# A change to a kernel

A Trainium2 kernel in raw Bass. Each change is traced through the code before it is run; then its result is given, and at the end why.

## The inputs

From the reference program:

~~~python
D_MODEL = 1024
BATCH = 1
SEQ = 512
DEPTH = 1
MEM_LEN = 256
POOL_WINDOWS = (2, 4, 8, 16)
POOL_GROUPS = 4
POOL_GROUP_DIM = D_MODEL // 8
POOL_DIM = POOL_GROUPS * POOL_GROUP_DIM
MLA_HEADS = 8
QK_NOPE_DIM = 128
QK_ROPE_DIM = 64
V_HEAD_DIM = 128
Q_LORA_RANK = 384
KV_LORA_RANK = 256
MLA_V_DIM = MLA_HEADS * V_HEAD_DIM
ROPE_THETA = 10000.0
Q_BLOCK = 128
XATTN_HEADS = 4
XATTN_HEAD_DIM = 128
XATTN_DIM = XATTN_HEADS * XATTN_HEAD_DIM
N_BRANCHES = 3
IN_SPLIT_SIZES = (POOL_DIM, Q_LORA_RANK, KV_LORA_RANK, QK_ROPE_DIM, XATTN_DIM, N_BRANCHES * D_MODEL)
D_IN = sum(IN_SPLIT_SIZES)
N_GROUPS = 4
EXPERTS_PER_GROUP = 8
N_EXPERTS = N_GROUPS * EXPERTS_PER_GROUP
TOP_K = 2
D_EXPERT = D_MODEL // 4
MOE_BLOCK = 128
RMS_EPS = 1e-6
NEG_INF = -1e30
DEPTH_2 = 2
HEAD_DIM = 64
A_Q_HEADS = 8
A_KV_HEADS = 2
WINDOW = 128
B_HEADS = 8
WIN_ROWS = 8
WIN_COLS = 16
QCOLS = 16
KCOLS = QCOLS + WIN_COLS
C_Q_HEADS = 8
C_KV_HEADS = 2
A_Q = A_Q_HEADS * HEAD_DIM
BRANCH_WIDTH = A_Q
def setup_inputs(seed=0):
    out = dict(first_inputs(seed))
    for name, value in second_inputs(seed + 1).items():
        if name != "x":
            out[name + "_2"] = value
    return out
def setup_inputs(seed=0):
    import zlib
    import numpy as np
    out = dict(_drawn_inputs(seed))
    spreads = {}
    factors = {'gate_b': 3.481,
     'q_norm_g': 3.494,
     'mem_norm_g': 3.924,
     'b_router_group': 5.914,
     'b_router_expert': 4.364,
     'ffn1_norm_2': 4.73,
     'mix_norm_2': 8.0,
     'sink_a_2': 8.0,
     'rpb_b_2': 6.037,
     'qnorm_c_2': 8.0,
     'knorm_c_2': 8.0,
     'ffn2_norm_2': 4.974,
     'final_norm_2': 2.728}
    for name, (base, spread) in spreads.items():
        noise = np.random.default_rng([zlib.crc32(name.encode()), seed]).standard_normal(out[name].shape)
        drawn = base * np.exp(spread * noise) if base else spread * noise
        out[name] = __import__('jax').numpy.asarray(drawn.astype(out[name].dtype))
    for name, factor in factors.items():
        out[name] = (out[name] * factor).astype(out[name].dtype)
    return out
~~~

## The kernel

This version passes the check below. Parts that the changes do not touch are left out, as marked.

~~~python
import math
from contextlib import ExitStack, contextmanager
import numpy as np
import concourse.bass as bass
from concourse import mybir
F32 = mybir.dt.float32
F32R = mybir.dt.float32r
I32 = mybir.dt.int32
ALU = mybir.AluOpType
ACT = mybir.ActivationFunctionType
AX = mybir.AxisListType
P = 128
D = 1024
DC = D // P
SEQ = 512
META = 16
L = SEQ + META
MEM = 256
HALF = L // 2
BANK = 512
N_ACC = 4
EPS = 1e-6
# ... lines 23 to 27 left out
QUAD = 4
# ... lines 29 to 31 left out
for _g, _units in enumerate(GROUPS):
    PLAN += [(_kind, _g, _j) for _j in range(_units // 2) for _kind in (GATE, UP)][_g > 0:]
    PLAN += [(GATE, _g + 1, 0)] * (_g + 1 < len(GROUPS))
    PLAN += [(DOWN, _g, _j) for _j in range(DC // 2)]
PAIRS = len(PLAN)
# ... lines 37 to 42 stand in the diff
    return GROUPS[g] // 2 if kind == DOWN else QUAD
def unit_pair_of(number):
    _, g, j = PLAN[number % PAIRS]
    return UNIT_PAIRS * (number // PAIRS) + sum(GROUPS[:g]) // 2 + j
# ... lines 47 to 53 left out
EXPERTS = 32
# ... lines 55 to 68 left out
for _name, _n in (("ident", P), ("ones", P), ("pairs", P), ("rot64", P),
                  ("eps", 1), ("falling", PER_GROUP), ("invf", 1), ("causal", SEQ), ("rising", 16), ("rows_of", EXPERTS), ("spare_of", EXPERTS), ("steps", 25), ("count", P), ("ids", 16), ("w_row", 3), ("before", P), ("band", 416 + 400), ("near", P + META),
# ... lines 71 to 99 left out
    def next(self, name, k=1):
        self.n[name] = self.n.get(name, 0) + k
        return self.now(name)
# ... lines 103 to 112 left out
    def loop(self, eng, times, first=0, **per):
        per = {(("acc", int(k[3:])) if k.startswith("acc") else k): v for k, v in per.items()}
        assert per["panel"] % 2 == 0, "a loop's body takes panels from both slots alike"
        before = dict(self.n)
# ... lines 117 to 148 left out
E_COLS = PANEL * P
# ... lines 150 to 152 left out
    def __init__(self, M, scores, lo, hi, turns, values, scale, mode="plain", table=None, head=None,
                 opens=False, closes=False, to=None, sink=None):
        self.M, self.scores, self.lo, self.hi, self.turns, self.values = M, scores, lo, hi, turns, values
        self.scale, self.mode, self.table, self.head = scale, mode, table, head
# ... lines 157 to 161 left out
PRODUCTS = [Product(EDGE, True, 1, ("pool", 1)), Product(V_BANK, True, 0, ("pool", 2)), Product(EDGE, False, 2, ("dve", 1)),
            Product(W_BANK, False, 5, ("pool", 3)), Product(EDGE, False, 3, ("dve", 2)), Product(Q_BANK, False, 6, ("dve", 3)),
            Product(EDGE, False, 4, ("pool", 4))]
A11, S1, S2, A12, S3, S4, A22 = range(7)
# ... lines 166 to 176 left out
        self.wide, self.slots, self.stride, self.tiles, self.scale = wide, slots, stride, tiles, scale
# ... lines 178 to 188 left out
def build(nc, mem, x, meta, positions, tables, g1, g2, tab, w8, wp, wexp, y, rows_in, rows_out):
# ... lines 190 to 194 left out
    with ctx:
        X = sb("X", [P, DC, L])
        at = nc.sbuf_base
        h_hi = sb("h_hi", [P, DC, L], F32R)
        e_h_hi = nc.alloc_sbuf_tensor_at("e_h_hi", [P, 2 * W_COLS], F32, offset=at)
        at = nc.sbuf_base
        h_lo = sb("h_lo", [P, DC, L], F32R)
        e_h_lo = nc.alloc_sbuf_tensor_at("e_h_lo", [P, 2 * W_COLS], F32, offset=at)
        at = nc.sbuf_base
# ... lines 204 to 207 left out
        at = nc.sbuf_base
# ... lines 209 to 212 left out
        at = nc.sbuf_base
        merged = sb("merged", [P, DC, L])
# ... lines 215 to 217 left out
        at = nc.sbuf_base
# ... lines 219 to 222 left out
        at = nc.sbuf_base
        w_hi = sb("w_hi", [P, 2, PANEL * P], F32R)
        e_w_hi = nc.alloc_sbuf_tensor_at("e_w_hi", [P, W_COLS], F32, offset=at)
        at = nc.sbuf_base
# ... lines 227 to 229 left out
        at = nc.sbuf_base
# ... lines 231 to 236 left out
        at = nc.sbuf_base
# ... lines 238 to 241 left out
        at = nc.sbuf_base
# ... lines 243 to 246 left out
        at = nc.sbuf_base
# ... lines 248 to 250 left out
        at = nc.sbuf_base
# ... lines 252 to 263 left out
        share = sb("share", [P, 2 * 4])
        q_root = sb("q_root", [P, 2 * 17])
        nought = sb("nought", [P, 1])
        ps = ctx.enter_context(nc.psum_tensor("ps", [P, 2 * N_ACC, BANK], F32))
        def table(name):
            return const[:, COLUMNS[name][0]:COLUMNS[name][0] + COLUMNS[name][1]]
        ident, ones, pairs = table("ident"), table("ones"), table("pairs")
# ... lines 271 to 296 left out
        acc_full = [sem(f"acc_full{i}") for i in range(N_ACC)]
        acc_free = [sem(f"acc_free{i}") for i in range(N_ACC)]
        src_ready = sem("src_ready")
        squares = sem("squares")
        sums_ready = sem("sums_ready")
# ... lines 302 to 331 left out
        weighed = sem("weighed")
        joint_ready = sem("joint_ready")
# ... lines 334 to 351 left out
        v_scaled = sem("v_scaled")
        b_ready = sem("b_ready")
        picked_used = sem("picked_used")
        v_ready = sem("v_ready")
# ... lines 356 to 384 left out
        summed = sem("summed")
# ... lines 386 to 509 left out
        def stretch(tile, at, n=E_COLS):
# ... lines 511 to 514 left out
        e_w = [[[tile[:, W_COLS * i:W_COLS * (i + 1)] for i in range(PARTS)] for tile in (e_hid_hi, e_hid_lo)],
               [[stretch(merged, 0, W_COLS), stretch(merged, W_COLS, W_COLS), e_h_hi[:, 0:W_COLS]],
# ... lines 517 to 522 left out
        picked = [[stretch(merged, E_COLS * i) for i in range(4)], x_rows + x_cols[0:2]]
        indices = flat(cs[:, :, :]).bitcast(I32)
        row_index, weight_index = indices[:, 0:2 * STEPS], indices[:, 2 * STEPS:2 * STEPS + PARTS * OVERFLOW]
        past = p_all[:, 512:512 + 8 * (STEPS + 1)].rearrange("p (a n) -> p a n", a=8)
        in_step = p_all[:, 768:768 + 8 * STEPS].rearrange("p (a n) -> p a n", a=8)
# ... lines 528 to 533 stand in the diff
            return 3 * m + 1
        def out_place(n):
            return place(n) - (n == BASE_STEPS - 1)
        def o_out_place(m):
# ... lines 538 to 543 left out
        joint_sum = e_h_hi[:, 5 * L:5 * L + SEQ]
        joint_gain, joint_weight = s_all[:, 448:448 + DC], sinks[:, 0:DC]
        def last_squares(c):
            return e_h_lo[:, L * c:L * (c + 1)] if c < DC - 1 else e_h_hi[:, 4 * L:5 * L]
# ... lines 548 to 557 left out
        def pair_raw(p, i):
# ... lines 559 to 561 left out
            return flat((merged[:, 6:8, :], cs[:, :, :])[i // 2])[:, BLOCK * (i % 2):BLOCK * (i % 2) + w]
        def hi_at(p, i):
            w = P * deep_of(p)
            if i in (A11, S1, S2):
                return front_hi[:, BLOCK * i:BLOCK * i + w]
            return {A12: fourth_hi, S3: third_hi, S4: fifth_hi, A22: sixth_hi}[i][:, 0:w]
        def lo_at(p, i):
            w = P * deep_of(p)
            if i in (A11, S1, S2):
                return front_lo[:, BLOCK * i:BLOCK * i + w]
            return fourth_lo[:, 0:w] if i == A12 else back_lo[:, BLOCK * (i - S3):BLOCK * (i - S3) + w]
        def s_one_at(p):
            return merged[:, 5, 0:P * deep_of(p)]
        def s_bank(p, i):
            return ps[:, {S2: 5, S3: 6, S4: 7}[i], 0:P * deep_of(p)]
        def v_halves(m, first=False):
            src = e_h_hi if first else flat(merged[:, 1:5, :])
            return src[:, 0:8 * m].rearrange("p (a c) -> p a c", c=m)
# ... lines 580 to 608 left out
        def _(pe):
# ... lines 610 to 624 left out
            def high_then_low(b, n, weights, acts, low):
# ... lines 626 to 634 left out
                ins.then_inc(acc_full[b], 1)
            def product(b, n, weights, acts, ready=None):
# ... lines 637 to 644 left out
                ins.then_inc(acc_full[b], 1)
# ... lines 646 to 822 left out
            def out_proj(n):
                ready = (merged_ready, T.now("merged"))
                T.next("merged", DC)
                second = operand[0] is hid_hi
# ... lines 827 to 920 left out
            for t in range(4):
# ... lines 922 to 926 left out
                ins.then_inc(acc_full[t], 1)
# ... lines 928 to 934 left out
            ins.then_inc(acc_full[b], 1)
# ... lines 936 to 939 left out
            ins.then_inc(acc_full[b], 1)
# ... lines 941 to 1006 left out
            for b in range(N_ACC):
                pe.wait_ge(acc_free[b], T.n[("acc", b)] + 1)
            for b in range(N_ACC):
# ... lines 1010 to 1030 left out
                turn(n + 1)
                o_gate_up(m, 1)
            down(n + 1)
            o_turn(m)
            o_down(m)
# ... lines 1036 to 1055 stand in the diff
            pe.matmul(ps[:, 2 * b, :], ones, joint_sum, start=True, stop=True).then_inc(acc_full[b], 1)
            def unit_pair(number, n, first, behind):
                m = n // 2
                step = number // PAIRS
# ... lines 1060 to 1065 left out
                def begun(i):
                    if i == A11:
                        if first:
                            pe.wait_ge(acc_free[0], T.now(("acc", 0)) + 1)
                            pe.wait_ge(b_ready, 3 * QUAD * step + 9)
                        if number == 0:
                            pe.matmul(ps[:, W_BANK, 0:m], ident, const[:, 0:m], start=True, stop=True)
# ... lines 1073 to 1076 left out
                    if i == S1:
# ... lines 1078 to 1081 left out
                    if i == S2:
                        pe.wait_ge(w_begun, number + 1)
                    if i == S3:
                        pe.wait_ge(q_begun, number + 1)
                    if i == A22:
# ... lines 1087 to 1091 left out
                    by, count = PRODUCTS[i].low
                    if by == "pool":
                        pe.wait_ge(pair_lo_pool, 4 * number + count)
                    else:
                        pe.wait_ge(pair_lo_dve, 3 * number + count)
# ... lines 1097 to 1099 left out
                def ended(i):
                    third = {A11: 1, S1: 1, S2: 2, A12: 3, S3: 2, S4: 3, A22: 3}[i]
                    if late:
                        pe.wait_ge(hid_ready, made + third)
                    else:
                        pe.wait_ge(b_ready, 3 * QUAD * step + 9 + third)
# ... lines 1106 to 1116 left out
                if held:
                    begun(A11)
                    begun(S1)
                    ended(A11).then_inc(product_done, 1)
                    ended(S1).then_inc(product_done, 1)
                else:
                    begun(A11).then_inc(product_done, 1)
                    begun(S1).then_inc(product_done, 1)
# ... lines 1125 to 1131 left out
            def ffn(step, n=L):
                def norm():
                    pe.wait_ge(sums_ready, T.next("sums"))
# ... lines 1135 to 1142 left out
            def mixer(n, at, taken):
# ... lines 1144 to 1146 left out
                for kind in "abc":
                    if kind == "b":
                        with T.loop(pe, 2, **(PAIRED_LOOP if meta else CLOSING_LOOP)):
                            for c in range(2):
# ... lines 1151 to 1154 left out
                                pe.transpose(ps[:, 2 * b, 0:P], t32[:, 0, 0:P], ident).then_inc(acc_full[b], 1)
# ... lines 1156 to 1160 left out
                                ins.then_inc(acc_full[b], 1)
                                pe.wait_ge(q_ready, T.next("q"))
                                paired_attention(blocked_pairs(meta), BLOCKED_B)
                    else:
                        def head_sums():
                            pe.wait_ge(squares, T.next("squares"))
# ... lines 1167 to 1216 left out
        def _(act):
# ... lines 1218 to 1222 left out
            def full(b=None):
                b, k = T.acc(b)
                act.wait_ge(acc_full[b], k)
                return b, k
# ... lines 1227 to 1244 left out
            def attention(steps, kind, base=0):
                def exps(t):
# ... lines 1247 to 1252 left out
                    if s.mode == "plain":
                        act.activation(out, score_bank(t)[0:s.M, s.lo:s.hi], ACT.Exp, bias=top,
                                       scale=s.scale, accum_out=total).then_inc(acc_free[b], 1)
# ... lines 1256 to 1346 left out
            for c in range(DC):
                if c % 4 == 0:
                    act.wait_ge(x_in[c // 4], 16)
                act.activation(x_squares[:, SEQ * c:SEQ * (c + 1)], X[:, c, META:L], ACT.Square).then_inc(squares, 1)
                act.wait_ge(normed_chunk, T.next("normed"))
                act.activation(h_hi[:, c, 0:SEQ], t32[:, 2 * (c % 2), 0:SEQ], ACT.Copy).then_inc(normed_hi, 1)
# ... lines 1353 to 1356 left out
            for c in range(DC):
                act.activation(mem_squares[:, MEM * c:MEM * (c + 1)], mem_raw[:, MEM * c:MEM * (c + 1)], ACT.Square).then_inc(squares, 1)
            for c in range(DC):
                act.wait_ge(normed_chunk, T.next("normed"))
                act.activation(hid4_hi[:, MEM * c:MEM * (c + 1)], t32[:, 2 * (c % 2), 0:MEM], ACT.Copy).then_inc(normed_hi, 1)
# ... lines 1362 to 1376 left out
            act.wait_ge(src_ready, T.next("src"))
# ... lines 1378 to 1403 left out
            for d in range(DC):
# ... lines 1405 to 1410 left out
                act.activation(h_hi[:, d, 0:SEQ], t32[:, 2 * (d % 2), 0:SEQ], ACT.Copy).then_inc(normed_hi, 1)
            b, k = full()
            T.next("panel")
            act.activation(logits_turned, ps[0:N_GROUPS + EXPERTS, 2 * b, :], ACT.Copy).then_inc(acc_free[b], 1)
            b, k = full()
            act.activation(token_root, ps[:, 2 * b, 0:4], ACT.Sqrt, bias=table("eps"), scale=1.0 / D).then_inc(acc_free[b], 1)
            T.acc()
            act.wait_ge(root_inverse, 1)
            for t in range(4):
# ... lines 1420 to 1425 left out
                act.activation(h_rows[t], acc_flat(t), ACT.Copy, scale=token_root[:, t:t + 1]).then_inc(acc_free[t], 1)
                act.drain().then_inc(h_rows_ready, 1)
            T.acc()
            T.acc()
            def keep_rows(s):
# ... lines 1431 to 1433 left out
                act.activation(y_rows[s % 2], acc_flat(2), ACT.Copy).then_inc(y_row, 1)
# ... lines 1435 to 1448 left out
                    act.wait_ge(o_turned, m)
                act.activation(o_act, ps[:, 7, 0:2 * P], ACT.Silu).then_inc(o_silu, 1)
            keep_rows(out_place(2 * m + 1))
            keep_rows(o_out_place(m))
# ... lines 1453 to 1461 stand in the diff
            def pair_high(number, i):
                if i == A11:
                    act.wait_ge(pair_in[number % 2], 16 * (1 + number % 2) * (number // 2 + 1))
                elif i not in RAW:
                    act.wait_ge({S1: s_one, S2: s_two if opening(number) else s_four, S3: s_three, S4: s_four}[i], number + 1)
                if number:
                    act.wait_ge(product_done, 7 * (number - 1) + i + 1)
                src = s_one_at(number) if i == S1 else pair_raw(number, RAW[i]) if i in RAW else s_bank(number, i)
                act.activation(hi_at(number, i), src, ACT.Copy).then_inc(pair_hi, 1)
            def edge_copied(number, m):
                act.wait_ge(product_done, 7 * number + A11 + 1)
                if number:
                    act.wait_ge(corner_taken, 4 * (number - 1) + C11 + 1)
                act.activation(ps[:, W_BANK, 0:m], ps[:, bank_of(number, EDGE), 0:m], ACT.Copy).then_inc(w_begun, 1)
            def fifth_copied(number, m):
                act.wait_ge(product_done, 7 * number + S1 + 1)
                if number:
                    act.wait_ge(v_added, number)
                act.activation(fifth_product[:, 0:m], ps[:, V_BANK, 0:m], ACT.Copy).then_inc(fifth_kept, 1)
            def first_copy(number):
# ... lines 1482 to 1484 left out
                act.activation(s_bank(number, S2), pair_raw(number, RAW[A11]), ACT.Copy).then_inc(first_copied, 1)
            def hidden_high(number, part, m):
                u, (v, count) = unit_pair_of(number), VARIANTS[part]
# ... lines 1488 to 1493 left out
                act.activation(hidden(number, PLAN[number % PAIRS][2], v, count, m, False), flat(v_staged(m)[:, v + (v > 0):v + (v > 0) + count, :]),
                               ACT.Copy).then_inc(hid_hi_done, 1)
            def operand_high(k, m, v, at, count):
                act.wait_ge(v_ready, T.next("v"))
                first = at + (at > 0)
                act.activation(fast_hi[:, k, at * m:(at + count) * m], flat(v[:, first:first + count, :]), ACT.Copy).then_inc(v_hi, 1)
            def operand_highs(k, high, m, v):
                if high:
                    operand_high(k, m, v, 2, 2)
                    operand_high(k, m, v, 4, 3)
                else:
                    operand_high(k, m, v, 0, 2)
            def operand_begun(step, d, gain, n, v):
                k, high = divmod(d, 2)
                c = ORDER[d]
                if k:
                    act.wait_ge(b_ready, 3 * QUAD * step + 3 * k - 1 + high)
                x = X[:, c, L - n:L]
                act.activation(flat(v[:, 6:8, :] if high else v[:, 1:3, :]), x, ACT.Copy,
                               scale=gain[0][:, gain[1] + c:gain[1] + c + 1]).then_inc(v_scaled, 1)
            def operand_chunk(step, d, gain, n, v):
                operand_begun(step, d, gain, n, v)
                act.activation(chunk_squares(d, n), X[:, ORDER[d], L - n:L], ACT.Square).then_inc(x_squared, 1)
                operand_highs(d // 2, d % 2, n // 2, v)
            def projected_chunk(step, d, gain, n):
                b, count = full(d % 2)
# ... lines 1520 to 1522 left out
                act.wait_ge(acc_free[b], count + 1)
                operand_chunk(step, d, gain, n, v_halves(n // 2))
            def mixer_chunk(d, gain, n):
                x = X[:, d, L - n:L]
                act.activation(hid_hi[:, d, 0:n], x, ACT.Copy, scale=gain[0][:, gain[1] + d:gain[1] + d + 1]).then_inc(x_hi, 1)
# ... lines 1528 to 1531 left out
            def ffn(step, n=L, chunk=None, load_layer=None):
# ... lines 1533 to 1537 left out
                def chunk_squared(number, row):
# ... lines 1539 to 1541 left out
                    act.activation(chunk_squares(d, n), X[:, chunks_of(number)[row], L - n:L], ACT.Square).then_inc(x_squared, 1)
# ... lines 1543 to 1545 left out
                for i, (kind, g, j) in enumerate(PLAN):
# ... lines 1547 to 1556 left out
                    if first:
                        act.wait_ge(norm_full, step + 1)
                        src = ps[:, Q_BANK:Q_BANK + 2, 0:HALF] if n == L else ps[:, Q_BANK, 0:n]
                        act.activation(as_acc(inverse[:, 0:n], n), src, ACT.Sqrt, scale=1.0 / D).then_inc(root_ready, 1)
# ... lines 1561 to 1616 left out
            def mixer(layer, n, at):
                meta = n == L
                for kind in "abc":
# ... lines 1620 to 1622 left out
                    if kind == "b":
                        with T.loop(act, 2, **(PAIRED_LOOP if meta else CLOSING_LOOP)) as g:
                            for c in range(2):
# ... lines 1626 to 1634 left out
                                act.activation(vb_flat[:, P * FIRST_TILE:P * (FIRST_TILE + 8)], acc_flat(b), ACT.Copy).then_inc(acc_free[b], 1)
                                paired_attention(blocked_pairs(meta), BLOCKED_B)
                    else:
                        def head_squares(c):
                            act.wait_ge(raw_q, T.next("raw"))
                            v = t32[:, c % 3, :]
                            if c and meta:
                                act.activation(meta_squares[:, META * (c - 1):META * c], v[:, 0:META], ACT.Square)
                            cols = slice(at if c else 0, L)
                            act.activation(squares_of(c)[:, cols], v[:, cols], ACT.Square).then_inc(squares, 1)
                        def query_root(j):
                            b, k = full()
                            if j == 3 and meta:
                                act.activation(q_root[0:4 * META, 32:34], ps[0:4 * META, 2 * b, 8:10], ACT.Sqrt,
                                               bias=table("eps")[0:4 * META], scale=1.0 / 64)
                            act.activation(q_root[:, 8 * j:8 * j + 8], ps[:, 2 * b, 0:8], ACT.Sqrt,
                                           bias=table("eps"), scale=1.0 / 64).then_inc(acc_free[b], 1)
                        def swap(c, b=None):
                            m, first = (n, at) if c else (L, 0)
                            src = t32[:, c % 3, first:L] if b is None else acc(b, m)
                            for to in range(4):
                                rows_to, rows_from = slice(32 * to, 32 * to + 32), slice(32 * (to ^ 1), 32 * (to ^ 1) + 32)
                                out = swapped_at[rows_to, c, first:L]
                                act.activation(out if b is None else as_acc(out, m), src[rows_from], ACT.Copy).then_inc(swapped, 1)
# ... lines 1659 to 1680 left out
                        T.acc(ACC_O)
                        paired_attention(grouped_pairs(kind, meta), GROUPED_A if kind == "a" else GROUPED_C)
                    merge(n, False)
                for d in range(DC):
# ... lines 1685 to 1719 stand in the diff
                n, at = (SEQ, META) if closing else (L, 0)
                def mixed(d):
                    act.wait_ge(layer_in, 16 * (layer + 1))
                    mixer_chunk(d, (p2, G2["mix"]), L)
# ... lines 1724 to 1735 left out
        def _(ve):
            T = Tally()
            def full(b=None):
                b, k = T.acc(b)
                ve.wait_ge(acc_full[b], k)
                return b, k
            def skip(b=None):
                return T.acc(b)
            def settle():
                ve.drain()
# ... lines 1746 to 1774 left out
            def norm_of_summed(n, src, gain, write, layer=None):
                ve.drain().then_inc(sums_ready, 1)
# ... lines 1777 to 1805 left out
            def scaled_raw(out, use=None, n=L, at=0):
                scaled(out, use, n, at)
                ve.drain().then_inc(raw_q, 1)
# ... lines 1809 to 1813 left out
            def copy_raw(out, n):
                copy(out, n)
                ve.drain().then_inc(raw_q, 1)
# ... lines 1817 to 1833 left out
            low, high = slice(0, 64), slice(64, 128)
            def attention(steps, kind, base=0):
# ... lines 1836 to 1851 left out
                def second(t):
# ... lines 1853 to 2031 left out
            def route():
# ... lines 2033 to 2040 left out
                D = s_sb[:, 1, 0:per * EXPERTS]
                both = s_sb[:, 1, 128:128 + 2 * per * EXPERTS]
# ... lines 2043 to 2121 left out
                count = ps[:, 2 * b, per * EXPERTS:(per + 1) * EXPERTS]
# ... lines 2123 to 2153 left out
                ve.tensor_tensor(at_column[:, :, :], in_steps(column_of, P), same_all(route_table("count"), P), ALU.is_equal)
# ... lines 2155 to 2287 left out
            with T.loop(ve, MLA_PAIRS, **MLA_LOOP) as g:
# ... lines 2289 to 2295 left out
                ve.drain().then_inc(q_ready, 1)
# ... lines 2297 to 2341 left out
            for d in range(DC):
# ... lines 2343 to 2347 left out
                if d < DC - 1:
                    add_square(SEQ, X[:, d:d + 1, META:L])
                h_low(d)
            add_square(SEQ, X[:, DC - 1:DC, META:L])
            ve.drain().then_inc(sums_ready, 1)
            ve.tensor_scalar(ident_r, ident, 1.0, None, ALU.mult).then_inc(ident_ready, 1)
            ve.wait_ge(route_in, 16)
            ve.drain().then_inc(moe_go, 1)
# ... lines 2356 to 2384 left out
            final_gain, first_gain = p1[:, G1["final"]:G1["final"] + DC], p1[:, G1["ffn1"]:G1["ffn1"] + DC]
            ve.tensor_tensor(joint_gain, final_gain, first_gain, ALU.mult)
            ve.tensor_tensor(joint_weight, final_gain, final_gain, ALU.mult)
            settle()
# ... lines 2389 to 2397 stand in the diff
                        ve.wait_ge(pair_in[number % 2], 16 * (1 + number % 2) * (number // 2 + 1))
                        first = pair_raw(number, 0)
                    else:
                        ve.wait_ge(first_copied, copies(number))
                        first = s_bank(number, S2)
                    ve.tensor_tensor(s_bank(number, S3), first, pair_raw(number, 1), ALU.subtract).then_inc(s_three, 1)
                elif i == S2 and not opening(number):
                    settle()
                    ve.tensor_tensor(s_bank(number, S2), pair_raw(number, RAW[A22]), s_bank(number, S3), ALU.subtract).then_inc(s_two, 1)
                elif i == S2:
                    ve.wait_ge(s_one, number + 1)
                    ve.tensor_tensor(s_bank(number, S2), s_one_at(number), pair_raw(number, 0), ALU.subtract).then_inc(s_two, 1)
                else:
                    settle()
                    ve.tensor_tensor(s_bank(number, S4), pair_raw(number, 2), s_bank(number, S2), ALU.subtract).then_inc(s_four, 1)
# ... lines 2413 to 2415 left out
            def hidden_low(number, part, m):
                (v, count), k = VARIANTS[part], PLAN[number % PAIRS][2]
                ve.wait_ge(hid_hi_done, 3 * unit_pair_of(number) + part + 1)
                ve.tensor_tensor(hidden(number, k, v, count, m, True), flat(v_staged(m)[:, v + (v > 0):v + (v > 0) + count, :]),
                                 hidden(number, k, v, count, m, False).bitcast(F32), ALU.subtract).then_inc(hid_ready, 1)
            def operand_low(k, m, v, at, count):
                ve.wait_ge(v_hi, T.next("v"))
                cols, first = slice(at * m, (at + count) * m), at + (at > 0)
                ve.tensor_tensor(fast_lo[:, k, cols], flat(v[:, first:first + count, :]), fast_hi[:, k, cols].bitcast(F32),
                                 ALU.subtract).then_inc(b_ready, 1)
            def operand_variants(high, m, v):
                if high:
                    ve.tensor_tensor(v[:, 3:5, :], v[:, 7:8, :].to_broadcast([P, 2, m]), v[:, 0:3:2, :],
                                     ALU.subtract).then_inc(v_ready, 1)
                    settle()
                    ve.tensor_tensor(v[:, 5, :], v[:, 6, :], v[:, 3, :], ALU.subtract).then_inc(v_ready, 1)
                else:
                    ve.tensor_tensor(v[:, 0, :], v[:, 2, :], v[:, 1, :], ALU.subtract).then_inc(v_ready, 1)
            def operand_lows(k, high, m, v):
                if high:
                    operand_low(k, m, v, 2, 2)
                    operand_low(k, m, v, 4, 3)
                else:
                    operand_low(k, m, v, 0, 2)
            def operand_parts(k, high, m, v, between=None):
                operand_variants(high, m, v)
                if between is not None:
                    between()
                operand_lows(k, high, m, v)
            def add_squares(d, n):
# ... lines 2446 to 2448 left out
                if d == DC - 1:
                    ve.drain().then_inc(sums_ready, 1)
            def operand_chunk(d, n, v):
                k, high = divmod(d, 2)
# ... lines 2453 to 2479 left out
            def quarter_begun(number, m):
                ve.wait_ge(product_done, 7 * number + S2 + 1)
                ve.wait_ge(fifth_kept, number + 1)
                ve.tensor_tensor(ps[:, Q_BANK, 0:m], ps[:, bank_of(number, EDGE), 0:m], fifth_product[:, 0:m], ALU.add).then_inc(q_begun, 1)
            def fifth_added(number, m):
                ve.wait_ge(product_done, 7 * number + S3 + 1)
# ... lines 2486 to 2581 left out
            def mixer(n, at, number):
# ... lines 2583 to 2589 left out
                for kind in "abc":
                    if kind == "b":
                        with T.loop(ve, 2, **(PAIRED_LOOP if meta else CLOSING_LOOP)) as g:
                            for c in range(2):
# ... lines 2594 to 2621 left out
                                def chunk(to, c=c, g=g):
                                    cols, count = (slice(0, META), META) if to == "meta" else (slice(META, L), BANK)
# ... lines 2624 to 2665 left out
                    if kind == "a":
# ... lines 2667 to 2674 left out
                        ve.drain().then_inc(q_ready, 1)
# ... lines 2676 to 2679 left out
                    else:
# ... lines 2681 to 2701 left out
                        ve.drain().then_inc(q_ready, 1)
# ... lines 2703 to 2711 left out
                    def values():
                        copy_values(ACC_O)
                        ve.drain().then_inc(q_ready, 1)
                    def last_queries():
# ... lines 2716 to 2725 left out
                        else:
                            ve.drain().then_inc(q_ready, 1)
# ... lines 2728 to 2731 left out
                ve.memset(merged[:, 0, :], EPS * D / P)
                for d in range(DC):
                    add_to_x(n, ORDER[d], cols=slice(at, L), b=d % 2)
                    operand_chunk(d, n, v_halves(n // 2))
                    if d == 2:
                        pair_sum(number, S2)
                        pair_sum(number, S3)
                    if d == 3:
                        pair_low(number, S2)
                        pair_sum(number, S4)
                    if d == 4:
# ... lines 2743 to 2774 stand in the diff
            pair_low(0, S4)
            final_root = skip(2)
            ve.memset(vb_flat[:, P * META_TILE:P * (META_TILE + 1)], 0.0)
            def invert_final(half):
# ... lines 2779 to 2793 left out
            def write_y(c, v, g, r):
                ve.scalar_tensor_tensor(merged[:, c, 0:SEQ], v, g, r, ALU.mult, ALU.mult).then_inc(y_ready, 1)
            norm_tail(SEQ, x_seq, (p1, G1["final2"]), DC, write_y)
        @block.gpsimd
        def _(pool):
            T = Tally()
            pool.sem_inc(lo_done, 2)
            def low_part(width):
                m = T.n.get("panel", 0)
# ... lines 2803 to 2843 left out
            def squares(step, number, n):
                for d, _ in enumerate(chunks_of(number), 2 * PLAN[number % PAIRS][2]):
# ... lines 2846 to 2849 left out
                    pool.tensor_tensor(merged[:, 0, 0:n], merged[:, 0, 0:n], chunk_squares(d, n), ALU.add).then_inc(signal, 1)
# ... lines 2851 to 2939 left out
        def _(sp):
            T = Tally()
            for half in range(2):
                chunks = slice(DC // 2 * half, DC // 2 * (half + 1))
                sp.dma_start(X[:, chunks, META:L], x[:, chunks, :]).then_inc(x_in[half], 16)
            sp.dma_start(mem_raw[:, 0:DC * MEM], mem).then_inc(mem_in, 16)
            sp.dma_start(X[:, :, 0:META], meta).then_inc(rest_in, 16)
            def load(width):
                m = T.n.get("panel", 0)
                sp.wait_ge(lo_done, T.next("panel"))
# ... lines 2950 to 2952 left out
                sp.dma_start(raw[:, m % 2, 0:width * P], src).then_inc(raw_in[m % 2], 16)
            def several(n):
                with T.loop(sp, n // 2, panel=2, w8=2):
                    load(PANEL)
                    load(PANEL)
            def load_pair(number):
                if number > 1:
                    sp.wait_ge(pair_lo_pool, 4 * (number - 1))
                if number % 2 == 0:
                    sp.dma_start(flat(qb[:, :, :])[:, 0:4 * BLOCK], wp[number, :, :]).then_inc(pair_in[0], 16)
                else:
                    for half, tile in enumerate((merged[:, 6:8, :], cs[:, :, :])):
                        sp.dma_start(flat(tile)[:, 0:2 * BLOCK], wp[number, :, 2 * BLOCK * half:2 * BLOCK * (half + 1)])\
                          .then_inc(pair_in[1], 16)
            several(AHEAD_OF_MLA)
            with T.loop(sp, MLA_PAIRS, panel=4, w8=4):
# ... lines 2969 to 2974 left out
            def e_load(n, i):
                if n > 1:
                    sp.wait_ge(*e_used(n - 2, i))
                for e in range(2):
                    sp.dma_start(e_w[n % 2][e][i], wexp[PARTS * (2 * n + e) + i, :, :]).then_inc(e_in[n % 2][PARTS * e + i], 16)
            sp.wait_ge(moe_go, 1)
            e_load(0, 0)
            e_load(0, 1)
            for t in range(4):
                sp.wait_ge(h_rows_ready, t + 1)
                sp.dma_start(rows_in[P * t:P * (t + 1), :], h_rows[t]).then_inc(rows_sent, 16)
            e_load(0, 2)
            sp.wait_ge(x_row_in[0], 16)
# ... lines 2988 to 2994 left out
                    e_load(n + 1, 2)
            for i in range(2):
                sp.wait_ge(y_row_out[i], 16 * (STEPS // 2))
            for t in range(4):
# ... lines 2999 to 3005 stand in the diff
            for step in range(2 * LAYERS):
                number = PAIRS * step
                for i, (kind, g, j) in enumerate(PLAN):
                    if i < PAIRS - 2 or step == CHAINED:
                        load_pair(number + 2)
                    number += 1
                    if step % 2 == 0 and kind == DOWN and g == len(GROUPS) - 1 and j == 1:
                        sp.wait_ge(hid_ready, 3 * UNIT_PAIRS * (step + 1))
                        load(PANEL)
                        load(PANEL)
                if step % 2 == 0:
                    several(MIX_PANELS - DC + 2)
                    sp.wait_ge(merged_ready, DC * (2 + step // 2))
# ... lines 3019 to 3022 left out
            for c in range(DC):
                sp.wait_ge(y_ready, c + 1)
                sp.dma_start(y[:, c, :], merged[:, c, 0:SEQ]).then_inc(y_out, 16)
            sp.wait_ge(y_out, 16 * DC)
# ... lines 3027 to 3032 left out
    at = 0
# ... lines 3034 to 3039 left out
def constant_tables():
    t = np.zeros((P, N_COLUMNS), np.float32)
    def put(name, a):
        at, n = COLUMNS[name]
        t[0:a.shape[0], at:at + n] = a
    p = np.arange(P)
    put("ident", np.eye(P))
    put("ones", np.ones((P, P)))
# ... lines 3048 to 3062 left out
    put("count", np.tile(np.arange(P), (P, 1)))
# ... lines 3064 to 3068 left out
    after = np.where(p[None, :] <= p[:, None], 0, NEG)
    put("causal", np.concatenate([np.zeros((P, SEQ - P)), after], axis=1))
    before = np.where(p[None, :] >= p[:, None], 0, NEG)
# ... lines 3072 to 3153 left out
        def two_heads(at, j, within=np.arange(64)):
# ... lines 3155 to 3157 left out
        at = {"a": 0, "b": 768, "c": 2304}
# ... lines 3159 to 3178 left out
def expert_panels(a):
    out = []
    for e in range(EXPERTS):
        both = np.concatenate([a["w_gate_e"][0][e], a["w_up_e"][0][e]], axis=1)
# ... lines 3183 to 3193 left out
    which = []
# ... lines 3195 to 3200 left out
        at = np.where(seen, (2 * WIN_COLS - 1) * (key_row - row + 7) + off, 15 * (2 * WIN_COLS - 1))
        at = np.broadcast_to(at, (8, WIN_COLS, 8, KEY_COLS)).reshape(P, BLOCK_KEYS)
        last_row = np.full((P, KEY_COLS), 15 * (2 * WIN_COLS - 1))
        last_row[:, BLOCK_META[b]:BLOCK_META[b] + META] += 1
        which.append(np.concatenate([at, last_row], axis=1))
    which = np.concatenate(which, axis=1)
# ... lines 3207 to 3241 left out
~~~

## The check

Each version is built for the chip and then run in the instruction-level simulator with its race detector on. The run must end, and the outputs must be finite and agree with the reference within bounds. A version can fail by a data race, a semaphore race, a deadlock, NaN or inf, wrong values, a read of memory that it has not written, or a refusal by the build. The simulator fills memory that was never written with NaN and refuses most reads of bytes that still belong to an earlier tile.

## Change 1, to the kernel above

~~~diff
--- before.py
+++ after.py
@@ -37,6 +37,8 @@
 UNIT_PAIRS = N_FF // 2
 CHAINED = 1
 BLOCK = QUAD * P
+EXIT_BANKS = (0, 2, 1, 3)
+EXIT_CHUNKS = [2 * _b + _c for _b in EXIT_BANKS for _c in range(2)]
 ORDER = [k + QUAD * high for k in range(QUAD) for high in range(2)]
 def deep_of(number):
     kind, g, _ = PLAN[number % PAIRS]
@@ -528,6 +530,10 @@
         e_act = [t32[:, i, 0:2 * P] for i in range(2)]
         a_cols = [t32[:, 2, 2 * P * i:2 * P * (i + 1)] for i in range(2)]
         o_act, o_cols = (t32[:, i, 2 * P:4 * P] for i in range(2))
+        def exit_parts(tile, t):
+            if t < 3:
+                return [tile]
+            return [tile.rearrange("p (h o c) -> p o h c", h=2, o=2)[:, o] for o in range(2)]
         def place(n):
             return 3 * (n // 2) + 2 * (n % 2)
         def o_place(m):
@@ -1036,20 +1042,22 @@
             for b in range(N_ACC):
                 take(b)
             for t in range(4):
-                pe.wait_ge(summed, t + 1)
-                for c in range(DC):
-                    ins = pe.transpose(ps[:, c, P * t:P * (t + 1)], picked[0][t][:, P * c:P * (c + 1)], ident)
-                    if t == 3 and c % 2:
-                        ins.then_inc(acc_full[c // 2], 1)
+                for half in range(2):
+                    if t == 3 or half == 0:
+                        pe.wait_ge(summed, t + half + 1)
+                    for c in EXIT_CHUNKS[4 * half:4 * half + 4]:
+                        ins = pe.transpose(ps[:, c, P * t:P * (t + 1)], picked[0][t][:, P * c:P * (c + 1)], ident)
+                        if t == 3 and c % 2:
+                            ins.then_inc(acc_full[c // 2], 1)
             b = take(0)
             upper = slice(P // 2, P)
-            for c in range(DC):
-                pe.wait_ge(squares, 2 * DC + c + 1)
+            for at, c in enumerate(EXIT_CHUNKS):
+                pe.wait_ge(squares, 2 * DC + at + 1)
                 sq = last_squares(c)
-                pe.matmul(ps[0:P // 2, 2 * b, :], ones[:, 0:P // 2], sq[:, META:L], start=c == 0, stop=c == DC - 1)
+                pe.matmul(ps[0:P // 2, 2 * b, :], ones[:, 0:P // 2], sq[:, META:L], start=at == 0, stop=at == DC - 1)
                 pe.matmul(ps[upper, 2 * b, :], joint_weight[:, c:c + 1].to_broadcast([P, P // 2]), sq[:, META:L],
-                          start=c == 0, stop=c == DC - 1)
-                ins = pe.matmul(ps[upper, 2 * b + 1, 0:META], ones[:, 0:P // 2], sq[:, 0:META], start=c == 0, stop=c == DC - 1)
+                          start=at == 0, stop=at == DC - 1)
+                ins = pe.matmul(ps[upper, 2 * b + 1, 0:META], ones[:, 0:P // 2], sq[:, 0:META], start=at == 0, stop=at == DC - 1)
             ins.then_inc(acc_full[b], 1)
             pe.wait_ge(joint_ready, 1)
             b = take(2)
@@ -1453,9 +1461,9 @@
             for b in range(N_ACC):
                 T.acc(b)
             for t in range(4):
-                first = picked[0][t]
                 act.wait_ge(picked_in[t], 32)
-                act.activation(first, first, ACT.Copy, scale=share[:, t:t + 1]).then_inc(weighed, 1)
+                for first in exit_parts(picked[0][t], t):
+                    act.activation(first, first, ACT.Copy, scale=share[:, t:t + 1]).then_inc(weighed, 1)
             def sum_root(n=L, b=None):
                 b, k = full(b)
                 act.activation(as_acc(t32[:, 1, 0:n], n), acc(b, n), ACT.Sqrt, scale=1.0 / D).then_inc(acc_free[b], 1)
@@ -1685,35 +1693,44 @@
                     projected_chunk(2 * layer + 1, d, (p2, G2["ffn2"]), n)
                     for i in {2: (A11, S1), 3: (S2, A12), 4: (S3, S4, A22)}.get(d, ()):
                         pair_high(PAIRS * (2 * layer + 1), i)
-            for b in range(N_ACC):
-                act.wait_ge(src_ready, T.next("src"))
-                for c in (2 * b, 2 * b + 1):
-                    act.activation(last_squares(c), X[:, c, :], ACT.Square).then_inc(squares, 1)
             def first_operand(c):
                 v, high = v_halves(HALF, c % 2 == 0), c // QUAD
                 out = flat(v[:, 6:8, :] if high else v[:, 1:3, :])
                 act.activation(out[:, 0:META], X[:, c, 0:META], ACT.Copy, scale=p1[:, G1["ffn1"] + c:G1["ffn1"] + c + 1])
                 act.activation(out[:, META:L], X[:, c, META:L], ACT.Copy, scale=joint_gain[:, c:c + 1]).then_inc(v_scaled, 1)
-            first_operand(0)
-            first_operand(QUAD)
-            for k in range(QUAD):
-                v = v_halves(HALF, k % 2 == 0)
-                if k == 0:
-                    first_operand(1)
-                operand_highs(k, 0, HALF, v)
-                if k == 0:
-                    first_operand(QUAD + 1)
-                operand_highs(k, 1, HALF, v)
-                if k + 2 < QUAD:
-                    act.wait_ge(b_ready, 3 * k + 3)
-                    first_operand(k + 2)
-                    first_operand(QUAD + k + 2)
-                for i in {2: (A11, S1), 3: (S2, A12, S3, S4, A22)}.get(k, ()):
-                    pair_high(0, i)
+            def squared(at):
+                for c in EXIT_CHUNKS[at:at + 2]:
+                    act.activation(last_squares(c), X[:, c, :], ACT.Square).then_inc(squares, 1)
+            def first_highs(k):
+                for high in range(2):
+                    operand_highs(k, high, HALF, v_halves(HALF, k % 2 == 0))
+            act.wait_ge(src_ready, T.next("src"))
+            squared(0)
+            act.wait_ge(src_ready, T.next("src"))
+            for c in (0, QUAD, 1, QUAD + 1):
+                first_operand(c)
+            squared(2)
+            first_highs(0)
+            first_highs(1)
+            act.wait_ge(src_ready, T.next("src"))
+            act.wait_ge(src_ready, T.next("src"))
+            squared(4)
+            act.wait_ge(b_ready, 3)
+            first_operand(2)
+            first_operand(QUAD + 2)
+            squared(6)
+            act.wait_ge(b_ready, 6)
+            first_operand(3)
+            first_operand(QUAD + 3)
+            first_highs(2)
+            pair_high(0, A11)
+            pair_high(0, S1)
+            first_highs(3)
             T.acc(0)
             b, count = full(2)
-            act.wait_ge(b_ready, 3 * QUAD)
             root(b, last_root, SEQ, D)
+            for i in (S2, A12, S3, S4, A22):
+                pair_high(0, i)
             T.next("raw", 2 * MEM_LOOP["raw"] + 1 + MLA_PAIRS * MLA_LOOP["raw"])
             for layer in range(LAYERS):
                 closing = layer == LAYERS - 1
@@ -2389,9 +2406,10 @@
             ve.tensor_scalar(joint_weight, joint_weight, EPS, None, ALU.add)
             settle()
             for t in range(4):
-                first, second = picked[0][t], picked[1][t]
-                ve.wait_ge(weighed, t + 1)
-                ve.scalar_tensor_tensor(first, second, share[:, 4 + t:5 + t], first, ALU.mult, ALU.add).then_inc(summed, 1)
+                both = zip(exit_parts(picked[0][t], t), exit_parts(picked[1][t], t))
+                for half, (first, second) in enumerate(both):
+                    ve.wait_ge(weighed, t + half + 1)
+                    ve.scalar_tensor_tensor(first, second, share[:, 4 + t:5 + t], first, ALU.mult, ALU.add).then_inc(summed, 1)
             def pair_sum(number, i):
                 if i == S3:
                     if opening(number):
@@ -2743,32 +2761,42 @@
                         pair_low(number, S3)
                         pair_low(number, S4)
             upper, rows_n = slice(P // 2, P), P // 2
-            for b in range(N_ACC):
+            for b in EXIT_BANKS:
                 full(b)
-                if b == 0:
-                    ve.memset(merged[0:P // 2, 0, :], 0.0)
-                    ve.memset(joint_sum[P // 2:P, :], 0.0)
                 x_two = X[:, 2 * b:2 * b + 2, META:L]
                 ve.tensor_tensor(x_two, x_two, ps[:, 2 * b:2 * b + 2, :], ALU.add).then_inc(acc_free[b], 1)
                 ve.drain().then_inc(src_ready, 1)
-                if b == N_ACC - 1:
+                if b == EXIT_BANKS[-1]:
                     ve.drain().then_inc(picked_used, 1)
-            for k in range(QUAD):
+            def first_variants(k):
                 for high in range(2):
                     ve.wait_ge(v_scaled, T.next("v_scaled"))
-                    operand_parts(k, high, HALF, v_halves(HALF, k % 2 == 0))
-                if k == 0:
-                    b, count = full(0)
-                    ve.tensor_scalar(joint_sum[0:rows_n, :], ps[0:rows_n, 2 * b, :], 1.0 / rows_n, None, ALU.mult)
-                    ve.drain().then_inc(joint_ready, 1)
-                    ve.tensor_scalar(merged[upper, 0, META:L], ps[upper, 2 * b, :], 1.0 / rows_n, EPS * EPS * D / rows_n,
-                                     ALU.mult, ALU.add)
-                    ve.tensor_scalar(merged[upper, 0, 0:META], ps[upper, 2 * b + 1, 0:META], 1.0 / rows_n, EPS * D / rows_n,
-                                     ALU.mult, ALU.add).then_inc(acc_free[b], 1)
-                    ve.drain().then_inc(sums_ready, 1)
-                if k == 2:
-                    pair_sum(0, S2)
-                    pair_sum(0, S3)
+                    if high:
+                        settle()
+                    operand_variants(high, HALF, v_halves(HALF, k % 2 == 0))
+            def first_lows(k):
+                for high in range(2):
+                    operand_lows(k, high, HALF, v_halves(HALF, k % 2 == 0))
+            first_variants(0)
+            first_variants(1)
+            first_lows(0)
+            first_lows(1)
+            ve.memset(merged[0:P // 2, 0, :], 0.0)
+            ve.memset(joint_sum[P // 2:P, :], 0.0)
+            first_variants(2)
+            b, count = full(0)
+            ve.tensor_scalar(joint_sum[0:rows_n, :], ps[0:rows_n, 2 * b, :], 1.0 / rows_n, None, ALU.mult)
+            ve.drain().then_inc(joint_ready, 1)
+            ve.tensor_scalar(merged[upper, 0, META:L], ps[upper, 2 * b, :], 1.0 / rows_n, EPS * EPS * D / rows_n,
+                             ALU.mult, ALU.add)
+            ve.tensor_scalar(merged[upper, 0, 0:META], ps[upper, 2 * b + 1, 0:META], 1.0 / rows_n, EPS * D / rows_n,
+                             ALU.mult, ALU.add).then_inc(acc_free[b], 1)
+            ve.drain().then_inc(sums_ready, 1)
+            first_variants(3)
+            first_lows(2)
+            first_lows(3)
+            pair_sum(0, S2)
+            pair_sum(0, S3)
             pair_low(0, S2)
             pair_sum(0, S4)
             pair_low(0, S3)
@@ -2999,7 +3027,7 @@
                 for slot in range(2):
                     at = SEQ * slot + P * t
                     sp.dma_start(picked[slot][t], rows_out[at:at + P, :]).then_inc(picked_in[t], 16)
-            sp.wait_ge(summed, 4)
+            sp.wait_ge(summed, 5)
             load_pair(0)
             sp.wait_ge(picked_used, 1)
             load_pair(1)
~~~

### Trace

1. The diff, hunk by hunk.
   - `EXIT_BANKS = (0, 2, 1, 3)` makes `EXIT_CHUNKS` = 0,1,4,5,2,3,6,7.
   - `exit_parts` splits tile t=3 into two column parts.
   - PE: transposes in two halves; waits on `summed`; the sums of squares follow the new order.
   - ACT: row weighting gives 5 increments of `weighed`; the exit block is rewritten (`src_ready`, `squares`, `v_scaled`, `v_hi`, `b_ready`), `act.wait_ge(b_ready, 3 * QUAD)` goes, and `root` moves ahead of five `pair_high` calls.
   - VE: five sums; banks in the new order; variants and lows separated; two memsets later; `pair_sum(0, S2)` and `pair_sum(0, S3)` after all lows.
   - SP: `summed` 5.

2. Do the two parts match the PE halves? A tile has 1024 columns, so h=2, o=2 leaves c=256. Part o=0 is columns 0-255 and 512-767, which are chunks 0,1,4,5; o=1 is chunks 2,3,6,7. `EXIT_CHUNKS[0:4]` is 0,1,4,5. Counts: ACT raises `weighed` 1,2,3 for t=0..2 and 4,5 for t=3. VE waits `t + half + 1` = 1,2,3,4,5. PE waits 1,2,3, then 4 and 5 at t=3. The parts are [P,2,256] with partitions in dim 0, and both operands get the same split, so the shapes agree. SP's 5 is the last value.

3. Are the banks finished when signalled? At t=3 the order gives c=1 to `acc_full[0]`, c=5 to `acc_full[2]`, c=3 to `acc_full[1]`, c=7 to `acc_full[3]`. VE takes 0,2,1,3. When VE reads banks 0,1 or 4,5, PE's transposes may be writing 2,3,6,7 only, or 4,5 while VE is on 0,1. These are separate banks. The later write to bank 0 goes through `take(0)`, released by VE's `acc_free[0]`. The Trainium skill (tensor engine) states that matmuls complete in program order, so t=0..2 are complete at any of these signals.

4. Squares. ACT runs `squared(0)` on chunks 0,1 after the first `src_ready`; `squared(2)` on 4,5 after the second; `squared(4)` on 2,3 and `squared(6)` on 6,7 after the fourth. PE waits `2 * DC + at + 1` and reads `EXIT_CHUNKS[at]`, the same order. `start=at == 0` opens each of the three groups once: quadrants 0-1 of bank 0, quadrants 2-3 of bank 0, quadrants 2-3 of bank 1. Nothing clears another group.

5. Earlier operand writes: can they hit rows still being transposed? `first_operand(1)` and `first_operand(QUAD + 1)` go to `merged[:, 1:5, :]`, flat columns 528 to 2639. `picked[0][3]` begins at 3072, and is the only tile PE may still read after `acc_full[2]`. Tiles 0..2 end at 3071 and are finished. The chain PE, `full(2)`, the second `src_ready` of the exit, ACT orders it. `first_operand(0)` goes to `e_h_hi` 0 to 2111; `last_squares(7)` begins at 4L = 2112 and `joint_sum` at 5L. Disjoint. VE's reads of `picked[1]` precede its bank adds. X chunks 0,4,1,5 are exactly the ones updated by then.

6. Variants and highs, first trip. `v_scaled` rises for chunks 0,4,1,5; VE consumes low k0, high k0, low k1, high k1. Each low raises `v_ready` once and each high twice: 1; 2,3; 4; 5,6. ACT's `first_highs(0)` waits 1,2,3 and `first_highs(1)` 4,5,6. The high variant reads `v[:, 0:3:2, :]`, whose plane 0 VE wrote just before. Is that ordered on VE? The Trainium skill (vector engine) warns that a same-engine read after a write is not safe; `settle()` under `if high` supplies a drain, and the inner `settle()` covers plane 3.

7. Buffer reuse. `first_operand(2)` overwrites the k=0 buffer after `b_ready` 3, which are VE's three lows of k=0; ACT's own highs preceded. `first_operand(3)` waits 6, the lows of k=1. VE's waits `v_hi` 1..6 are met by highs already issued. Total `v_scaled` is 8, `v_ready` 12, `b_ready` 12, so the first pairs' 9 to 12 thresholds remain.

8. Could the engines wait in a circle? VE after `first_lows(1)` needs `v_scaled` 5,6: ACT gives them after `b_ready` 3. VE then stops at `full(0)`, needing all squares; ACT issues `squared(6)` before its next wait, `b_ready` 6, already given. VE passes, then needs `v_scaled` 7,8, given. ACT's `first_highs(2)` needs `v_ready` 7-9, given by `first_variants(2)`. `pair_high(0, A11)` needs `pair_in[0]` from SP after `summed` 5; `pair_high(0, S1)` needs `s_one`, whose producer is left out, and it was awaited before too. `first_highs(3)` needs `first_variants(3)`. `root` needs the joint matmul, which needs `joint_ready` and `acc_free[2]`, both given by then. VE's lows of k=2,3 need only highs issued before `root`. No circle.

9. The last pairs. VE's `pair_sum(0, S2)` writes bank 5, S3 bank 6, S4 bank 7; X adds from them are long done by VE itself. `root` reads bank 4, a different bank, so VE and ACT may run together. ACT's order A11, S1, S2, A12, S3, S4, A22 is unchanged, so `pair_hi` counts hold. `pair_low(0, S2)` waits for a high that comes after `root`; `root` does not wait on VE's tail.

10. Moved memsets. `merged[0:P // 2, 0, :]` and `joint_sum[P // 2:P, :]` are now written after `first_lows(1)`. Readers: the joint matmul behind `joint_ready`, raised by a drain after the memset; the norm behind `sums_ready`, likewise. Columns 0-527 of `merged` lie in `picked[0][0]`, finished. Both moves hold.

11. `picked_used` is raised at `EXIT_BANKS[-1]` = 3, the last bank, so all transposes are read out before SP loads pair 1 into `merged[:, 6:8, :]`.

12. The removed `b_ready` 12 wait before `root`. What did it guard? Previously `pair_high(0, S4)` stood ahead of it and waits `s_four`, which VE issues after all twelve lows, so the wait largely repeated an order already held. Now neither stands ahead of `root`, which can run while VE reads `v` for k=2,3. A clash with the lows needs `last_root` to lie in `e_h_hi` 0-2111, `merged[:, 1:5, :]`, or the `fast_hi`/`fast_lo` rows. The definition of `last_root` is left out; no printed line places it there. PSUM is clear: bank 4 is filled before `acc_full[2]`. This stays open as a risk, not a finding.

13. Weighing. Counts, order, banks and buffer reuse all close on printed lines. The riskiest printed access is `first_operand(1)` into `merged` while PE still transposes tile 3; the second `act.wait_ge(src_ready, T.next("src"))` together with 2640 < 3072 closes it. The one unresolved point is the placement of `last_root`, which would give a data race if it overlapped. The forecast is a pass, with that reservation.

Verdict before the run: it passes the check (chance of passing: 73 in 100).

### Result

The version passed the check. It also gave the right result on a Trainium2 chip.

## Why change 1 passed

A near version failed with a data race:

~~~text
RaceCondition: Single-core race (core 0)
READ(e_h_hi_49) without proper synchronization with prior op WRITE(e_h_hi_49) which is DVE instruction #764, but this READ is only synchronized with DVE instructions through #763.
Prior Instruction I-32718 : DVE TensorTensor wait:S[v_scaled]>=1 out=[dt.float32@e_h_hi_49_set:[[4096, 128], [1, 264]]] in=[dt.float32@e_h_hi_49_set+528:[[4096, 128], [1, 264]], dt.float32@e_h_hi_49_set+264:[[4096, 128], [1, 264]]] op=AluOpType.subtract  update:S[v_ready]++1
[cut]
~~~

From that version to this one:

~~~diff
--- before.py
+++ after.py
@@ -2772,4 +2772,6 @@
                 for high in range(2):
                     ve.wait_ge(v_scaled, T.next("v_scaled"))
+                    if high:
+                        settle()
                     operand_variants(high, HALF, v_halves(HALF, k % 2 == 0))
             def first_lows(k):
~~~

The place most easily broken is the new `first_variants`. For each `k` the low turn writes plane 0, `v[:, 0, :] = v[:, 2, :] - v[:, 1, :]`, and the high turn reads it back in `v[:, 0:3:2, :]`, both on VE. Previously `operand_parts` put `operand_lows` between them: its `ve.wait_ge(v_hi, T.next("v"))` is met only after ACT has waited on `v_ready`, which the plane-0 subtraction raises, so that subtraction was complete. This change moves the lows behind both variants, so that protection is gone. The wait on `v_scaled` comes from ACT and says nothing of VE's own write.

`if high: settle()` restores the order, since `settle` is `ve.drain()`. The near version lacks just those two lines. Its message names the writer: DVE #764, a subtraction of columns from 264 from columns from 528 of `e_h_hi`, stored at column 0, waiting `v_scaled` >= 1. That is `k` = 0, low, with 264 columns a plane. The reader is cut off; it is likely the high turn's `v[:, 3:5, :]` subtraction, synchronised only through #763.

The deciding rule is in the message and in the Trainium skill on the vector engine: program order on VE does not make a read after a write safe. The near version on a chip: not run.

The trace in hindsight. The forecast was right. Step 6 decided it: it asked whether the high variant's read of plane 0 is ordered after VE's write and closed it with `settle()`, the line whose absence failed in the near version. Step 13 named `first_operand(1)` as the riskiest access instead; that one is closed by the second `src_ready` and 2640 < 3072, as stated. Its counts hold on recount: 5 for `weighed` and `summed`, 8 for `v_scaled`, 12 each for `v_ready` and `b_ready`. Step 12 left `last_root` open, its definition being left out; the pass shows no race there in the simulator. Step 8 rested on the left-out producer of `s_one`, step 9 on the left-out `pair_low`, and the 3072 of step 5 on the left-out `PANEL`.

To carry over. When a change moves a cross-engine wait from between two VE instructions, check whether the second reads what the first wrote; if so, and no wait or drain left between them covers that write, a drain or a semaphore wait must take its place.
